# A change to a kernel

A Trainium2 kernel in Tile. Each change is traced through the code before it is run; then its result is given, and at the end why.

## The inputs

From the reference program:

~~~python
D_MODEL = 1024
BATCH = 1
SEQ = 512
DEPTH = 1
BRANCH_WIDTH = D_MODEL
N_BRANCH = 3
EPS = 1e-6
NEG_INF = -1e30
FORCED = 1e4
LRU_WIDTH = BRANCH_WIDTH
LRU_BLOCKS = 8
LRU_BLOCK = LRU_WIDTH // LRU_BLOCKS
CONV_WIDTH = 4
LRU_C = 8.0
NSA_HEADS = 16
NSA_KV_HEADS = 4
NSA_GROUP = NSA_HEADS // NSA_KV_HEADS
NSA_HEAD_DIM = BRANCH_WIDTH // NSA_HEADS
NSA_WIDTH = NSA_HEADS * NSA_HEAD_DIM
CMP_BLOCK = 32
CMP_STRIDE = 16
CMP_HIDDEN = 256
SLC_BLOCK = 64
SLC_TOP_N = 8
SLC_Q_BLOCK = 64
WINDOW = 256
Q_BLOCK = 128
GLA_HEADS = 4
GLA_KEY_WIDTH = D_MODEL // 2
GLA_VALUE_WIDTH = BRANCH_WIDTH
GLA_DK = GLA_KEY_WIDTH // GLA_HEADS
GLA_DV = GLA_VALUE_WIDTH // GLA_HEADS
GLA_GATE_RANK = 16
GLA_TAU = 16.0
GLA_CHUNK = 32
REL_BUCKETS = 32
REL_MAX_EXACT = 16
REL_MAX_DIST = 128
D_FF = -(-8 * D_MODEL // (3 * 256)) * 256
IN_WIDTH = sum(IN_SIZES)
kernel_name = "hybrid_rglru_nsa_gla_block"
_drawn_inputs = setup_inputs
def setup_inputs(seed: int = 0) -> dict:
    key = jax.random.key(seed)
    ks = jax.random.split(key, 20)
    f32 = jnp.float32
    def nrm(k, shape, scale):
        return jax.random.normal(k, shape, f32) * scale
    u = jax.random.uniform(ks[8], (DEPTH, LRU_WIDTH), f32, 0.9, 0.999)
    s = u ** (1.0 / LRU_C)
    return {
        "x": nrm(ks[0], (BATCH, SEQ, D_MODEL), 1.0),
        "rel_table": nrm(ks[1], (REL_BUCKETS, NSA_HEADS), 0.5),
        "norm_g": 1.0 + nrm(ks[2], (DEPTH, 4, D_MODEL), 0.05),
        "w_in": nrm(ks[3], (DEPTH, D_MODEL, IN_WIDTH), D_MODEL ** -0.5),
        "conv_w": nrm(ks[4], (DEPTH, CONV_WIDTH, LRU_WIDTH), CONV_WIDTH ** -0.5),
        "conv_b": nrm(ks[5], (DEPTH, LRU_WIDTH), 0.01),
        "lru_w_gates": nrm(ks[6], (DEPTH, 2, LRU_BLOCKS, LRU_BLOCK, LRU_BLOCK), LRU_BLOCK ** -0.5),
        "lru_b_gates": nrm(ks[7], (DEPTH, 2, LRU_WIDTH), 0.01),
        "lru_lambda": jnp.log(s) - jnp.log1p(-s),
        "cmp_pos": nrm(ks[9], (DEPTH, 2, CMP_BLOCK, NSA_HEAD_DIM), 0.1),
        "cmp_w1": nrm(ks[10], (DEPTH, 2, CMP_BLOCK * NSA_HEAD_DIM, CMP_HIDDEN), (CMP_BLOCK * NSA_HEAD_DIM) ** -0.5),
        "cmp_w2": nrm(ks[11], (DEPTH, 2, CMP_HIDDEN, NSA_HEAD_DIM), CMP_HIDDEN ** -0.5),
        "gla_wa2": nrm(ks[12], (DEPTH, GLA_GATE_RANK, GLA_KEY_WIDTH), GLA_GATE_RANK ** -0.5),
        "gla_ba": 1.0 + nrm(ks[13], (DEPTH, GLA_KEY_WIDTH), 0.5),
        "gla_norm": 1.0 + nrm(ks[14], (DEPTH, GLA_DV), 0.05),
        "w_branch": nrm(ks[15], (DEPTH, N_BRANCH, BRANCH_WIDTH, D_MODEL), BRANCH_WIDTH ** -0.5),
        "w_out": nrm(ks[16], (DEPTH, D_MODEL, D_MODEL), D_MODEL ** -0.5),
        "w_ffn_in": nrm(ks[17], (DEPTH, D_MODEL, 2 * D_FF), D_MODEL ** -0.5),
        "w_ffn_out": nrm(ks[18], (DEPTH, D_FF, D_MODEL), D_FF ** -0.5),
    }
def setup_inputs(seed=0):
    import zlib
    import numpy as np
    out = dict(_drawn_inputs(seed))
    spreads = {}
    factors = {'lru_b_gates': 31.647}
    for name, (base, spread) in spreads.items():
        noise = np.random.default_rng([zlib.crc32(name.encode()), seed]).standard_normal(out[name].shape)
        drawn = base * np.exp(spread * noise) if base else spread * noise
        out[name] = __import__('jax').numpy.asarray(drawn.astype(out[name].dtype))
    for name, factor in factors.items():
        out[name] = (out[name] * factor).astype(out[name].dtype)
    return out
~~~

## The kernel

This version passes the check below. Parts that the changes do not touch are left out, as marked.

~~~python
import math
from contextlib import ExitStack
import numpy as np
import concourse.bass as bass
import concourse.tile as tile
from concourse import mybir
from concourse._compat import with_exitstack
F32 = mybir.dt.float32
F32R = mybir.dt.float32r
I32 = mybir.dt.int32
AF = mybir.ActivationFunctionType
OP = mybir.AluOpType
AX = mybir.AxisListType
PSUM = bass.MemoryType.PSUM
DRAM = bass.MemoryType.DRAM
S, D, DFF = 512, 1024, 2816
TB = S // 128
# ... lines 18 to 20 left out
G, R, HD = 4, 4, 64
NCMP = 31
CH = 32
GELU_C = math.sqrt(2.0 / math.pi)
LRU_X, LRU_G, NSA_Q, NSA_KV = 0, 1024, 2048, 3072
NSA_GATE, GLA_Q, GLA_K, GLA_V, GLA_OG, GLA_LR, MERGE = 4608, 4656, 5168, 5680, 6704, 7728, 7744
INW = 10816
K_CMP, V_CMP, K_SLC, V_SLC, K_WIN, V_WIN = (NSA_KV + 256 * i for i in range(6))
JMAX = 511
# ... lines 30 to 38 stand in the diff
    n = np.maximum(dist, 0)
    nf = np.maximum(n, 16).astype(np.float32)
    large = 16 + (np.log(nf / np.float32(16)) / np.float32(math.log(8)) * np.float32(16)).astype(np.int32)
    return np.where(n < 16, n, np.minimum(large, 31))
def bias_select():
    d1 = JMAX - np.arange(LINE)
    d2 = WMAX - np.arange(WLINE)
    b1 = np.where(d1 >= 0, rel_bucket(d1), 32)
# ... lines 47 to 50 left out
def hybrid_block_kernel(ctx, tc, x, rel_table, norm_g, w_in, conv_w, conv_b, lru_w_gates, lru_b_gates,
# ... lines 52 to 54 left out
    v_, a_, g_, pe, sy = nc.vector, nc.scalar, nc.gpsimd, nc.tensor, nc.sync
    def dap(t, off, ap):
        return bass.AP(tensor=t.tensor, offset=t.offset + off, ap=[list(p) for p in ap])
    def f(t):
        return t.bitcast(F32)
    consts = ctx.enter_context(tc.tile_pool(name="consts", bufs=1))
    wpool = ctx.enter_context(tc.tile_pool(name="wpool", bufs=3))
    dram = ctx.enter_context(tc.tile_pool(name="dram", bufs=1, space=DRAM))
    state = {"lo": 0}
    def load_raw(aps, tag="wraw"):
        raw = wpool.tile([128, 1024], F32, name="wraw")
        for sel_, ap in aps:
            sy.dma_start(sel_(raw), ap)
        return raw
    def split_w(raw, lo_eng):
        hi = wpool.tile([128, 1024], F32R, name="whi")
        lo = wpool.tile([128, 1024], F32R, name="wlo")
        a_.copy(hi, raw)
        lo_eng.tensor_tensor(lo, raw, f(hi), op=OP.subtract)
        return hi, lo
    lo_engines = {"v": [v_], "g": [g_], "vg": [v_, g_]}
# ... lines 76 to 80 left out
    def piece(w, off, width, segs, kh):
        aps = []
        p = 0
        for c, n in segs:
            aps.append((lambda t, p=p, n=n: t.rearrange("p (k c) -> p k c", k=4)[:, :, p:p + n],
                        dap(w, off + kh * 512 * width + c, [[width, 128], [128 * width, 4], [1, n]])))
            p += n
        hi, lo = split_w(load_raw(aps), lo_eng())
        return hi.rearrange("p (k c) -> p k c", k=4), lo.rearrange("p (k c) -> p k c", k=4)
    def chunk(w, off, width, segs):
        return [piece(w, off, width, segs, kh) for kh in range(2)]
    def mm3(ps, lh, ll, rh, rl, first, last):
        pe.matmul(ps, lh, rh, start=first, stop=False)
# ... lines 94 to 114 stand in the diff
                mm3(ps[tb], ah[:, kk, t], al[:, kk, t], h[:, k], l[:, k],
                    kk == 0 and tb % 2 == 0, kk == 7 and tb % 2 == 1)
                if k % 2:
                    yield
    def gemm_t(ch, act, pools=None):
        ps = psum_t(pools)
        for kh in range(2):
            (h, l), (ah, al) = ch[kh], act
            for part_ in (h, l):
                for n in range(2):
                    c = slice(n * 128, n * 128 + 128)
                    for k in range(4):
                        kk = kh * 4 + k
                        pe.matmul(ps[n], part_[:, k, c], ah[:, kk], start=kk == 0 and part_ is h,
                                  stop=kk == 7 and part_ is l)
                        if part_ is h:
                            pe.matmul(ps[n], h[:, k, c], al[:, kk], start=False, stop=False)
        return ps
    def gemm_tok(ch, act):
        ps = psum_tok()
        for kh in range(2):
            for _ in steps_tok(ps, ch[kh], kh, act):
                pass
        return ps
    ident = consts.tile([128, 128], F32)
    ii = consts.tile([128, 64], F32)
    blkmask = consts.tile([128, 4], F32)
# ... lines 142 to 145 left out
    g_.memset(ident, 1.0)
    g_.affine_select(ident, ident, pattern=[[1, 128]], compare_op=OP.is_equal, fill=0.0, base=0, channel_multiplier=-1)
    v_.memset(cst[:, 0:1], EPS)
    v_.memset(cst[:, 1:2], 1.0)
    hp = ctx.enter_context(tc.tile_pool(name="hp", bufs=1))
    hh = hp.tile([128, 8, S], F32R, name="hh")
    hl = hp.tile([128, 8, S], F32R, name="hl")
    hT = (hh, hl)
    def rstd_of(ss, n, pool):
        w = ss.shape[1]
# ... lines 156 to 158 left out
        v_.tensor_scalar(m, ss, 1.0 / n, EPS, op0=OP.mult, op1=OP.add)
# ... lines 160 to 166 left out
        v_.tensor_scalar(t, t, -0.5, 1.5, op0=OP.mult, op1=OP.add)
        v_.tensor_tensor(r, r, t, op=OP.mult)
        return r
    def transpose_split(src, tb, dst, pool, tag):
        dh, dl = dst
        for q4 in range(2):
            ps = pool.tile([128, 4, 128], F32, name="tps", tag=tag)
            for j in range(4):
                ft = q4 * 4 + j
                pe.transpose(ps[:, j], src[:, ft * 128:(ft + 1) * 128], ident)
            o_h = dh[:, q4 * 4:q4 * 4 + 4, tb * 128:(tb + 1) * 128]
            o_l = dl[:, q4 * 4:q4 * 4 + 4, tb * 128:(tb + 1) * 128]
# ... lines 179 to 188 stand in the diff
    mo = tc.tile_pool(name="mo", bufs=1, side="right")
    mo_pool = mo.__enter__()
    line_d = dram.tile([16, LINE + WLINE], F32, name="line_d")
    with tc.tile_pool(name="pre", bufs=1) as pp:
        xts = [pp.tile([128, D], F32, name=f"xt{tb}") for tb in range(TB)]
        for tb in range(TB):
            sy.dma_start(xts[tb], x[0, tb * 128:(tb + 1) * 128, :])
        g8 = pp.tile([8, 128], F32, name="g8")
        a_.dma_start(g8, dap(norm_g, 0, [[128, 8], [1, 128]]))
        wz = pp.tile([128, 128], F32, name="wz")
        v_.memset(wz, 0.0)
        a_.activation(cst[:, 2:3], cst[:, 0:1], AF.Sqrt)
        gp8 = po.tile([128, 128], F32, name="gp8", tag="o")
        for i in range(WARM):
            pe.matmul(gp8, wz, wz, start=True, stop=True)
# ... lines 204 to 210 stand in the diff
            a_.activation(jk, xt, AF.Square, accum_out=ss)
            rs = rstd_of(ss, D, pp)
            v_.tensor_scalar(xt, xt, rs[:, 0:1], None, op0=OP.mult)
            for ft in range(8):
                pe.transpose(tps[ft][:, tb * 128:(tb + 1) * 128], xt[:, ft * 128:(ft + 1) * 128], ident)
        for ft in range(8):
            a_.activation(hh[:, ft], tps[ft], AF.Copy, scale=g0[:, ft:ft + 1])
            v_.scalar_tensor_tensor(hl[:, ft], tps[ft], g0[:, ft:ft + 1], f(hh[:, ft]), op0=OP.mult, op1=OP.subtract)
    def small_consts(pp):
        v_.tensor_tensor(ii, ident[:, 0:64], ident[:, 64:128], op=OP.add)
        b32 = pp.tile([128, 4], F32, name="b32")
        b32b = pp.tile([128, 4], F32, name="b32b")
        g_.iota(b32, pattern=[[-32, 4]], base=0, channel_multiplier=1, allow_small_or_imprecise_dtypes=True)
        v_.tensor_scalar(b32b, b32, 0.0, None, op0=OP.is_ge)
        v_.tensor_scalar(b32, b32, 32.0, None, op0=OP.is_lt)
        v_.tensor_tensor(blkmask, b32, b32b, op=OP.mult)
        pi = pp.tile([128, 1], F32, name="pi")
# ... lines 228 to 237 stand in the diff
        sy.dma_start(pr[32:40], dap(conv_b, 0, [[128, 8], [1, 128]]))
        sy.dma_start(pr[40:48], dap(lru_lambda, 0, [[128, 8], [1, 128]]))
        sy.dma_start(pr[48:64], dap(lru_b_gates, 0, [[128, 16], [1, 128]]))
        sy.dma_start(pr[64:68], dap(gla_ba, 0, [[128, 4], [1, 128]]))
        tb33 = pp.tile([33, 16], F32, name="tb33")
        v_.memset(tb33, NEG)
        sy.dma_start(tb33[0:32], rel_table)
        selt = []
        for c0, n in ((0, LINE), (LINE, WLINE)):
            t = pp.tile([33, n], F32, name="selt", tag="bias", bufs=NBIAS)
            sy.dma_start(t, sel[:, c0:c0 + n])
            selt.append(t)
        return ws, pr, tb33, selt
    def small_params(pp, ws, pr, tb33, selt):
        pps = pt.tile([128, 128], F32, name="pps", tag="pt")
        pe.transpose(pps, pr, ident)
        v_.tensor_copy(par, pps)
        for (c0, n), t in zip(((0, LINE), (LINE, WLINE)), selt):
            line = pp.tile([16, n], F32, name="line", tag="bias", bufs=NBIAS)
            for c in range(0, n, 512):
                m = min(512, n - c)
                lps = pt.tile([128, 512], F32, name="lps", tag="pt")
                pe.matmul(lps[:16, :m], tb33, t[:, c:c + m], start=True, stop=True)
                v_.tensor_copy(line[:, c:c + m], lps[:16, :m])
            sy.dma_start(line_d[:, c0:c0 + n], line)
    def small_proj(pp, ws):
        w2 = pp.tile([128, 8, 128], F32R, name="ws2", tag="p1", bufs=NP1)
        v_.tensor_copy(w2[:, :, 0:64], ws)
        v_.tensor_tensor(w2[:, :, 64:128], ws, f(w2[:, :, 0:64]), op=OP.subtract)
        sps = pa.tile([128, S], F32, name="sps", tag="a")
        for k in range(8):
            pe.matmul(sps, w2[:, k], hh[:, k], start=k == 0, stop=False)
            pe.matmul(sps, w2[:, k], hl[:, k], start=False, stop=k == 7)
        lr = pp.tile([16, S], F32, name="lr", tag="t_o", bufs=2)
        a_.copy(lr, sps[64:80])
        v_.tensor_tensor(lr, lr, sps[0:16], op=OP.add)
        v_.memset(f(smallT), 0.0)
        v_.tensor_copy(smallT[0:16], lr)
# ... lines 276 to 282 stand in the diff
        a_.activation(gates, gps[:, :, 16:64], AF.Sigmoid)
    actx = ExitStack()
    yb = yf.tile([128, 2, R, S], F32, name="yf")
    M = mo_pool.tile([128, 8, S], F32, name="M")
    w1s = [M.rearrange("p k (j c) -> p (k j) c", j=2), yb.rearrange("p g r (j c) -> p (g r j) c", j=2)]
    def load_w1(kind):
        for j8 in range(2):
            sy.dma_start(w1s[kind][:, j8 * 8:j8 * 8 + 8],
# ... lines 291 to 300 stand in the diff
            for gi in range(2):
                for u in range(2):
                    (a_.copy if u else v_.tensor_copy)(x2[u * 64:u * 64 + 64, 2 * gp + gi],
                                                       pv[gi * 64:gi * 64 + 64, :, u])
    def cmp_blocks(kind, x2):
        pos = par[:, 68 + 16 * kind:84 + 16 * kind]
        xp = []
        for jh in range(2):
            t = ap_.tile([128, 8, G, 32], F32, name="xp", tag="p1", bufs=NP1)
            v_.memset(t[:, :, :, 31:32], 0.0)
            for g in range(G):
                src = x2[:, g].rearrange("p (c j) -> p c j", j=8)
                v_.tensor_tensor(t[:, :, g, 0:31].rearrange("p j c -> p c j"), src[:, jh:jh + 31],
                                 pos[:, None, jh * 8:jh * 8 + 8].to_broadcast([128, 31, 8]), op=OP.add)
            xp.append(t)
        return xp
    def cmp_hid(kind, xp, hid, part):
        w1 = w1s[kind]
        for j4 in part:
            for hb in range(2):
                for jj in range(4):
                    j = j4 * 4 + jj
                    pe.matmul(hid[hb], w1[:, j, hb * 128:hb * 128 + 128],
                              xp[j // 8][:, j % 8].rearrange("p g c -> p (g c)"), start=j == 0, stop=j == 15)
# ... lines 325 to 331 stand in the diff
            a_.activation(sq, sq, AF.Tanh, scale=GELU_C)
            v_.scalar_tensor_tensor(ge[:, hb], sq, 1.0, hid[hb], op0=OP.add, op1=OP.mult)
        return ge
    def cmp_out(kind, ge):
        w2t = ap_.tile([128, 2, 128], F32, name="w2t")
        for d2 in range(2):
            sy.dma_start(w2t[:, :, d2 * 64:d2 * 64 + 64],
                         dap(cmp_w2, kind * 256 * 64, [[64, 128], [128 * 64, 2], [1, 64]]))
        if kind == 0:
            ps = pa.tile([128, 128], F32, name="kcps", tag="a")
            for hb in range(2):
# ... lines 343 to 374 stand in the diff
        def load():
            if len(pcs) < len(todo):
                jb, kh = todo[len(pcs)]
# ... lines 378 to 440 stand in the diff
            sl2, oc, ow = slice(S, S + 32 + nw), 0, 32
        else:
# ... lines 443 to 615 stand in the diff
    mp = mctx.enter_context(tc.tile_pool(name="mp", bufs=1))
    def split_y(src):
        yh = yp.tile([128, 8, S], F32R, name="yh")
        yl = yp.tile([128, 8, S], F32R, name="yl")
        for k in range(8):
            a_.copy(yh[:, k], src[:, k])
            v_.tensor_tensor(yl[:, k], src[:, k], f(yh[:, k]), op=OP.subtract)
        return yh, yl
    def branch_chunk(i, col):
        if i != 1:
            return chunk(w_branch, i * D * D, D, [(col, 256)])
        res = []
        for gp in range(2):
            aps = []
            for gi in range(2):
                aps.append((lambda t, gi=gi: t[gi * 64:gi * 64 + 64].rearrange("p (k c) -> p k c", k=4),
                            dap(w_branch, D * D + (gp * 512 + gi * 256) * D + col,
                                [[D, 64], [64 * D, 4], [1, 256]])))
            hi, lo = split_w(load_raw(aps), lo_eng())
            res.append((hi.rearrange("p (k c) -> p k c", k=4), lo.rearrange("p (k c) -> p k c", k=4)))
        return res
    def merge(i, Y, last=None, cs=range(4)):
        for c in cs:
            if i == 1:
                sgs = [M[:, 2 * c], M[:, 2 * c + 1]]
                for sg in sgs:
                    a_.activation(sg, sg, AF.Sigmoid)
            else:
                gch = chunk(w_in, 0, INW, [(MERGE + i * D + c * 256, 256)])
                sgs = [mp.tile([128, S], F32, name="sg", bufs=2) for _ in range(2)]
                for sg, ps in zip(sgs, gemm_t(gch, hT)):
                    a_.activation(sg, ps, AF.Sigmoid)
            for j, ps in enumerate(gemm_t(branch_chunk(i, c * 256), Y)):
                k = 2 * c + j
                v_.tensor_tensor(sgs[j], sgs[j], ps, op=OP.mult)
                if i == 1:
                    continue
                (v_ if last else g_).tensor_tensor(M[:, k], M[:, k], sgs[j], op=OP.add)
                if last:
                    a_.copy(last[0][:, k], M[:, k])
                    v_.tensor_tensor(last[1][:, k], M[:, k], f(last[0][:, k]), op=OP.subtract)
    lctx = ExitStack()
    lp = lctx.enter_context(tc.tile_pool(name="lru", bufs=1))
    ya = mp.tile([128, 8, S], F32, name="ya")
    wa = mp.tile([128, 512], F32R, name="wa", tag="sg", bufs=2)
    wr = mp.tile([16, 512], F32, name="wr", tag="sg", bufs=2)
    sy.dma_start(wr, gla_wa2[0])
    v_.memset(f(wa), 0.0)
    for r in (0, 64):
        a_.copy(wa[r:r + 16], wr)
    v_.tensor_tensor(wa[32:48], wr, f(wa[0:16]), op=OP.subtract)
    def log1p_small(e, pool, w):
# ... lines 668 to 670 left out
        v_.tensor_scalar(u, e, 1.0, None, op0=OP.add)
        a_.activation(l, u, AF.Ln)
        v_.tensor_scalar(u, u, -1.0, None, op0=OP.add)
        v_.tensor_scalar(m, u, 0.0, None, op0=OP.is_equal)
        v_.tensor_tensor(u, u, m, op=OP.add)
        v_.reciprocal(u, u)
        v_.tensor_tensor(u, u, l, op=OP.mult)
        v_.tensor_tensor(u, u, m, op=OP.max)
        v_.tensor_tensor(u, u, e, op=OP.mult)
# ... lines 680 to 685 left out
    v_.tensor_tensor(e8, sn8, lam, op=OP.min)
    a_.activation(e8, e8, AF.Exp)
    l8 = log1p_small(e8, lp, 8)
    v_.scalar_tensor_tensor(sp8, sn8, 0.0, l8, op0=OP.max, op1=OP.add)
    v_.tensor_scalar(sn8, sp8, -8.0, None, op0=OP.mult)
    v_.tensor_scalar(sp8, sp8, 8.0, None, op0=OP.mult)
    def lru_x(cp):
        xch_ = chunk(w_in, 0, INW, [(LRU_X + cp * 256, 256)])
        cts = (2 * cp, 2 * cp + 1)
# ... lines 695 to 697 left out
        for j, ps in enumerate(gemm_t(xch_, hT)):
# ... lines 699 to 702 left out
            v_.tensor_scalar(xc[:, j], xa[:, 3:], w(3), par[:, 32 + cts[j]:33 + cts[j]], op0=OP.mult, op1=OP.add)
# ... lines 704 to 711 left out
        for kk in range(2):
# ... lines 713 to 717 left out
        v_.tensor_tensor(gwl, raw, f(gwh), op=OP.subtract)
        ga = lp.tile([128, 2, S], F32, name="ga", bufs=2)
        for j, ps in enumerate(gemm_t(gch_, hT)):
# ... lines 721 to 733 left out
        g_.tensor_tensor(g2, ga, ga, op=OP.mult)
        v_.tensor_scalar(g2, g2, 0.044715, 1.0, op0=OP.mult, op1=OP.add)
        g_.tensor_tensor(g2, g2, ga, op=OP.mult)
        for j, ct in enumerate(cts):
            a_.activation(th[:, j], rr[:, j], AF.Tanh, scale=sp8[:, ct:ct + 1])
        a_.activation(g2, g2, AF.Tanh, scale=GELU_C)
        for j, ct in enumerate(cts):
            a_.activation(rr[:, j], rr[:, j], AF.Exp, scale=sn8[:, ct:ct + 1])
        g_.tensor_tensor(ii_, ii_, xc, op=OP.mult)
        a2 = lp.tile([128, 2, S], F32, name="a2")
        v_.tensor_tensor(a2, rr, rr, op=OP.mult)
        v_.scalar_tensor_tensor(a2, a2, 1.0, th, op0=OP.add, op1=OP.mult)
        a_.activation(a2, a2, AF.Sqrt)
        v_.tensor_tensor(ii_, ii_, a2, op=OP.mult)
        v_.scalar_tensor_tensor(ga, g2, 1.0, ga, op0=OP.add, op1=OP.mult)
# ... lines 749 to 752 left out
    for cp in range(4):
# ... lines 754 to 763 left out
    gp_ = gctx.enter_context(tc.tile_pool(name="gla", bufs=1))
# ... lines 765 to 783 left out
        ps = pa.tile([128, S], F32, name="zps", tag="a") if h < 2 else pt.tile([128, S], F32, name="zps", tag="pt")
# ... lines 785 to 788 left out
        a_.activation(e, ps, AF.Abs, bias=ba)
        v_.tensor_scalar(m, ps, ba, 0.0, op0=OP.add, op1=OP.min)
        zs.append((e, m))
    for e, m in zs:
        a_.activation(e, e, AF.Exp, scale=-1.0)
    for e, m in zs:
        a_.activation(e, e, AF.Ln, bias=cst[:, 1:2])
    for h, (e, m) in enumerate(zs):
        g_.tensor_tensor(e, m, e, op=OP.subtract)
        v_.tensor_tensor_scan(BB[h], cmask, e, 0.0, op0=OP.mult, op1=OP.add)
    merge(1, Yb, cs=ZC)
    def gla_head(h, Yc):
# ... lines 801 to 807 left out
        a_.activation(eb, B, AF.Exp, scale=1 / 16)
        a_.activation(en, B, AF.Exp, scale=-1 / 16)
        g_.tensor_tensor(ee.rearrange("p (n c) -> p n c", c=CH), Bc[:, :, 31:32].to_broadcast([128, 16, CH]), Bc,
                         op=OP.subtract)
        a_.activation(ee, ee, AF.Exp, scale=1 / 16)
        d = eb.rearrange("p (b n c) -> p b n c", b=4, c=CH)[:, :, :, 31]
        QT = gp_.tile([128, 4, 7, CH], F32, name="qt")
        QS = gp_.tile([128, 4, 4, CH], F32, name="qs")
# ... lines 816 to 820 left out
        v_.tensor_tensor(KT, psk, en, op=OP.mult)
        v_.tensor_tensor(KE, psk, ee, op=OP.mult)
# ... lines 823 to 835 left out
        ps = pa.tile([128, 4, 128], F32, name="atps", tag="a")
# ... lines 837 to 853 left out
        for tb, ps in enumerate(gemm_tok(vch, hT)):
            a_.copy(V[:, tb], ps)
        tps = pt.tile([128, 3, 128], F32, name="kst", tag="pt")
# ... lines 857 to 860 left out
        ST = gp_.tile([128, 3, 256], F32, name="st")
# ... lines 862 to 881 left out
        for tb, ps in enumerate(gemm_tok(och, hT)):
            sg = gp_.tile([128, 256], F32, name="gsg", bufs=2)
# ... lines 884 to 912 left out
    def wo_piece(i):
        hf, c, kh = i // 4, i // 2 % 2, i % 2
# ... lines 915 to 924 left out
    def wo_use(ps, i, tb):
        t = slice(tb * 128, tb * 128 + 128)
        c, kh = i // 2 % 2, i % 2
# ... lines 928 to 934 left out
        for hf, ps in enumerate(pss):
# ... lines 936 to 948 left out
    def wo_psum():
        return [pg.tile([128, 512], F32, name="gps", tag="g") for _ in range(2)]
    h2 = [hp.tile([128, 8, S], F32R, name=n) for n in ("hh", "hl")]
    wo = []
    pss = [wo_psum(), wo_psum()]
    for i in range(8):
        wo.append(wo_piece(i))
        for tb in range(2):
            wo_use(pss[tb][i // 4], i, tb)
    mixes = [out_norm(tb, pss[tb]) for tb in range(2)]
    for tb in (2, 3):
        ps = wo_psum()
# ... lines 961 to 967 left out
    c0, c1 = ffn_chunk(0), ffn_chunk(1)
    pss = [[pg.tile([128, S], F32, name="gps", tag="g") for _ in range(2)] for _ in range(2)]
# ... lines 970 to 988 left out
    fp = ctx.enter_context(tc.tile_pool(name="ffn", bufs=1))
    NF = DFF // 128
    ah = fp.tile([128, NF, S], F32R, name="ah")
    al = fp.tile([128, NF, S], F32R, name="al")
    def ffn_act(j, ps, pu):
        sg = fp.tile([128, S], F32, name="fsg", bufs=2)
        a_.activation(sg, ps, AF.Silu)
        v_.tensor_tensor(sg, sg, pu, op=OP.mult)
# ... lines 997 to 1003 left out
    with tc.tile_pool(name="facc", bufs=1, space=PSUM) as fa, tc.tile_pool(name="fin", bufs=1) as fi:
# ... lines 1005 to 1021 left out
        for hf in range(2):
# ... lines 1023 to 1030 left out
        for tb in range(TB):
# ... lines 1032 to 1044 left out
_INS = ['x', 'rel_table', 'norm_g', 'w_in', 'conv_w', 'conv_b', 'lru_w_gates', 'lru_b_gates', 'lru_lambda', 'cmp_pos', 'cmp_w1', 'cmp_w2', 'gla_wa2', 'gla_ba', 'gla_norm', 'w_branch', 'w_out', 'w_ffn_in', 'w_ffn_out']
_OUTS = [((1, 512, 1024), 'float32')]
def kernel(**inputs):
# ... lines 1048 to 1053 left out
    feed = [(name, inputs[name]) for name in _INS] + [("sel", bias_select())]
    for name, a in feed:
        a = np.ascontiguousarray(a)
        arrays[f"in_{name}_dram"] = a
        args.append(nc.dram_tensor(f"in_{name}_dram", a.shape, _mybir.dt.from_np(a.dtype), kind="ExternalInput").ap())
    for i, (shape, dtype) in enumerate(_OUTS):
        dt = _mybir.dt.from_np(np.dtype(dtype))
        args.append(nc.dram_tensor(f"out_{i}_dram", shape, dt, kind="ExternalOutput").ap())
# ... lines 1062 to 1065 left out
~~~

## The check

Each version is built for the chip and then run in the instruction-level simulator with its race detector on. The run must end, and the outputs must be finite and agree with the reference within bounds. A version can fail by a data race, a semaphore race, a deadlock, NaN or inf, wrong values, a read of memory that it has not written, or a refusal by the build. The simulator fills memory that was never written with NaN and refuses most reads of bytes that still belong to an earlier tile. Tile gives a tile its slot at its first write; tiles of one tag take their slots in the order in which the code first writes them, while other ready work may be reordered; a deadlock over slots is found when the kernel is built.

## Change 1, to the kernel above

~~~diff
--- before.py
+++ after.py
@@ -30,9 +30,9 @@
 LINE = 640
 WARM = 14
 ZC = (2, 3)
-ORDER = "sos"
-RATE = [0.8, 0.8, 0.8, 0.8]
-NBIAS, NP1, NP2 = 4, 4, 3
+QORD = (0, 3, 1, 2)
+RATE = 4.6
+NQ, NP1, NP2, NPSB, NBIAS = 4, 3, 3, 5, 4
 WMAX = 383
 WLINE = 512
 def rel_bucket(dist):
@@ -94,21 +94,21 @@
         pe.matmul(ps, lh, rl, start=False, stop=False)
         pe.matmul(ps, ll, rh, start=False, stop=last)
     def psum_t(pools=None):
-        return [p.tile([128, S], F32, name="gps", tag=t) for p, t in (pools or ((pg, "g"), (pg, "g")))]
+        return [p.tile([128, S], F32, name="gps", tag=t) for p, t in (pools or gpools)]
     def psum_tok():
-        ps = [pg.tile([128, 2, 256], F32, name="gps", tag="g") for _ in range(2)]
+        ps = [p.tile([128, 2, 256], F32, name="gps", tag=t) for p, t in gpools]
         return [ps[tb // 2][:, tb % 2] for tb in range(TB)]
-    def steps_t(ps, pc_, kh, act):
-        (h, l), (ah, al) = pc_, act
-        for n in range(2):
-            c = slice(n * 128, n * 128 + 128)
+    def steps_t(ps, pcs, n, act):
+        ah, al = act
+        c = slice(n * 128, n * 128 + 128)
+        for kh, (h, l) in enumerate(pcs):
             for k in range(4):
-                mm3(ps[n], h[:, k, c], l[:, k, c], ah[:, kh * 4 + k], al[:, kh * 4 + k],
+                mm3(ps, h[:, k, c], l[:, k, c], ah[:, kh * 4 + k], al[:, kh * 4 + k],
                     kh + k == 0, kh * 4 + k == 7)
                 yield
-    def steps_tok(ps, pc_, kh, act):
+    def steps_tok(ps, pc_, kh, act, tbs=range(TB)):
         (h, l), (ah, al) = pc_, act
-        for tb in range(TB):
+        for tb in tbs:
             t = slice(tb * 128, tb * 128 + 128)
             for k in range(4):
                 kk = kh * 4 + k
@@ -179,10 +179,11 @@
             a_.copy(o_h, ps)
             v_.tensor_tensor(o_l, ps, f(o_h), op=OP.subtract)
     psum_ctx = ExitStack()
-    pg = psum_ctx.enter_context(tc.tile_pool(name="pg", bufs=2, space=PSUM))
-    pa = psum_ctx.enter_context(tc.tile_pool(name="pa", bufs=3, space=PSUM))
+    pg = psum_ctx.enter_context(tc.tile_pool(name="pg", bufs=1, space=PSUM))
+    pa = psum_ctx.enter_context(tc.tile_pool(name="pa", bufs=4, space=PSUM))
     pt = psum_ctx.enter_context(tc.tile_pool(name="pt", bufs=2, space=PSUM))
     po = psum_ctx.enter_context(tc.tile_pool(name="po", bufs=1, space=PSUM))
+    gpools = [(pg, "g"), (po, "o")]
     smallT = consts.tile([128, S], F32R)
     gates = consts.tile([128, TB, 48], F32)
     yf = ctx.enter_context(tc.tile_pool(name="yf", bufs=1, side="right"))
@@ -204,7 +205,7 @@
         pe.transpose(gp8[:, 0:8], g8, ident[0:8, 0:8])
         v_.tensor_copy(g0, gp8[:, 0:8])
         tps = [p.tile([128, S], F32, name="tps", tag=t) for p, t in
-               ((pg, "g"), (pg, "g"), (pt, "pt"), (pt, "pt"), (pa, "a"), (pa, "a"), (pa, "a"), (po, "o"))]
+               ((pg, "g"), (pa, "a"), (pt, "pt"), (pt, "pt"), (pa, "a"), (pa, "a"), (pa, "a"), (po, "o"))]
         for tb, xt in enumerate(xts):
             ss = pp.tile([128, 1], F32, name=f"ss{tb}")
             jk = pp.tile([128, D], F32, name="jk")
@@ -228,10 +229,10 @@
         g_.iota(pi, pattern=[[0, 1]], base=96, channel_multiplier=-1, allow_small_or_imprecise_dtypes=True)
         v_.tensor_scalar(validc, pi, 0.0, None, op0=OP.is_ge)
     def small_inputs(pp):
-        ws = pp.tile([128, 8, 64], F32, name="ws", tag="psb", bufs=3)
+        ws = pp.tile([128, 8, 64], F32, name="ws", tag="psb", bufs=NPSB)
         sy.dma_start(ws[:, :, 0:16], dap(w_in, GLA_LR, [[INW, 128], [128 * INW, 8], [1, 16]]))
         sy.dma_start(ws[:, :, 16:64], dap(w_in, NSA_GATE, [[INW, 128], [128 * INW, 8], [1, 48]]))
-        pr = pp.tile([128, 128], F32, name="pr", tag="psb", bufs=3)
+        pr = pp.tile([128, 128], F32, name="pr", tag="psb", bufs=NPSB)
         v_.memset(pr, 0.0)
         sy.dma_start(pr[68:100], dap(cmp_pos, 0, [[128, 32], [1, 128]]))
         sy.dma_start(pr[0:32], dap(conv_w, 0, [[128, 32], [1, 128]]))
@@ -276,7 +277,7 @@
         v_.tensor_copy(smallT[32:48], lr)
         v_.tensor_tensor(smallT[64:80], lr, f(smallT[0:16]), op=OP.subtract)
         gps = pt.tile([128, TB, 64], F32, name="gtps", tag="pt")
-        srev = pp.tile([128, TB, 128], F32, name="srev", tag="psb", bufs=3)
+        srev = pp.tile([128, TB, 128], F32, name="srev", tag="psb", bufs=NPSB)
         v_.tensor_copy(srev, sps.rearrange("p (b c) -> p b c", b=TB)[:, :, ::-1])
         for tb in range(TB):
             pe.matmul(gps[:, tb], srev[:, tb], ii, start=True, stop=True)
@@ -291,10 +292,11 @@
                          dap(cmp_w1, kind * 2048 * 256 + j8 * 1024 * 256, [[256, 128], [128 * 256, 8], [1, 256]]))
     ap_ = actx.enter_context(tc.tile_pool(name="att", bufs=1))
     KW = 2 * S + 64
-    KH = [ap_.tile([128, 2, KW], F32R, name=f"kh{i}") for i in range(2)]
+    KH = [ap_.tile([128, KW], F32R, name=f"kh{i}") for i in range(2)]
     KL = [ap_.tile([128, KW], F32R, name=f"kl{i}") for i in range(2)]
     VV = [ap_.tile([128, TB, 256], F32, name=f"vv{i}") for i in range(2)]
-    VC = [ap_.tile([64, 2, HD], F32, name=f"vc{i}") for i in range(G)]
+    VC = ap_.tile([128, G, HD], F32, name="vc")
+    PC = [ap_.tile([128, 128], F32, name=f"pc{i}") for i in range(TB)]
     def cmp_in(ch, x2):
         for gp, ps in enumerate(gemm_t(ch, hT)):
             pv = ps.rearrange("p (t u) -> p t u", u=2)
@@ -325,7 +327,7 @@
     def cmp_mlp(kind, hid):
         ge = ap_.tile([128, 2, 128], F32, name="ge", tag="t_o", bufs=2)
         for hb in range(2):
-            sq = ap_.tile([128, 128], F32, name="gsq", tag="psb", bufs=3)
+            sq = ap_.tile([128, 128], F32, name="gsq", tag="psb", bufs=NPSB)
             a_.activation(sq, hid[hb], AF.Square)
             v_.tensor_scalar(sq, sq, 0.044715, 1.0, op0=OP.mult, op1=OP.add)
             v_.tensor_tensor(sq, sq, hid[hb], op=OP.mult)
@@ -343,32 +345,18 @@
                 pe.matmul(ps, w2t[:, hb], ge[:, hb], start=hb == 0, stop=hb == 1)
             pv = ps.rearrange("p (g c) -> p g c", g=G)
             for gp in range(2):
-                for c0 in (S, 2 * S + 32):
-                    o = KH[gp][:, :, c0:c0 + 32]
-                    a_.mul(o, pv[:, 2 * gp:2 * gp + 2], 0.5)
-                    for gi in range(2):
-                        r = slice(gi * 64, gi * 64 + 64)
-                        v_.scalar_tensor_tensor(KL[gp][r, c0:c0 + 32], pv[r, 2 * gp + gi], 0.5, f(o[r, gi]),
-                                                op0=OP.mult, op1=OP.subtract)
+                for gi in range(2):
+                    r = slice(gi * 64, gi * 64 + 64)
+                    o, o2 = [t[r].rearrange("p (u c) -> p u c", u=2)[:, :, S:] for t in (KH[gp], KL[gp])]
+                    src = pv[r, 2 * gp + gi][:, None, :].to_broadcast([64, 2, 32])
+                    a_.mul(o, src, 0.5)
+                    v_.scalar_tensor_tensor(o2, src, 0.5, f(o), op0=OP.mult, op1=OP.subtract)
         else:
-            ps = pa.tile([64, G, HD], F32, name="vcps", tag="a")
-            gr = ap_.tile([128, 2, G, 2, 32], F32, name="gr", tag="p1", bufs=NP1)
+            ps = pa.tile([128, HD], F32, name="vcps", tag="a")
             for hb in range(2):
-                v_.tensor_copy(gr[:, hb], ge[:, hb].rearrange("p (g c) -> p g c", g=G)[:, :, None, :]
-                               .to_broadcast([128, G, 2, 32]))
-            for g in range(G):
-                for hb in range(2):
-                    pe.matmul(ps[:, g], gr[:, hb, g].rearrange("p r c -> p (r c)"), w2t[:, hb, 0:64],
-                              start=hb == 0, stop=hb == 1)
-            for g in range(G):
-                v_.scalar_tensor_tensor(VC[g], ps[:, g][:, None, :].to_broadcast([64, 2, HD]), 0.5,
-                                        blkmask[0:64, 0:2, None].to_broadcast([64, 2, HD]),
-                                        op0=OP.mult, op1=OP.mult)
-    def job(segs, evac, tok=False):
-        return segs, evac, tok
-    def do(jb):
-        segs, evac, tok = jb
-        evac((gemm_tok if tok else gemm_t)(chunk(w_in, 0, INW, segs), hT))
+                pe.matmul(ps, ge[:, hb], w2t[:, hb, 0:64], start=hb == 0, stop=hb == 1)
+            v_.scalar_tensor_tensor(VC, ps[:, None, :].to_broadcast([128, G, HD]), 0.5,
+                                    blkmask[:, :, None].to_broadcast([128, G, HD]), op0=OP.mult, op1=OP.mult)
     def feed(jobs):
         todo = [(jb, kh) for jb in jobs for kh in range(2)]
         pcs = []
@@ -378,63 +366,79 @@
                 pcs.append(piece(w_in, 0, INW, jb[0], kh))
         load()
         load()
+        load()
         yield
-        for i, (jb, kh) in enumerate(todo):
-            segs, evac, tok = jb
-            if kh == 0:
-                ps = psum_tok() if tok else psum_t()
-            load()
-            yield from (steps_tok if tok else steps_t)(ps, pcs[i], kh, hT)
-            if kh:
-                evac(ps)
+        for i, (segs, evac, tok) in enumerate(jobs):
+            two = pcs[2 * i:2 * i + 2]
+            for n in range(2):
+                ps = pg.tile([128, S], F32, name="gps", tag="g")
+                if tok:
+                    pv = ps.rearrange("p (b c) -> p b c", b=2)
+                    tbs = (2 * n, 2 * n + 1)
+                    both = {tb: pv[:, tb % 2] for tb in tbs}
+                    st = (steps_tok(both, two[kh], kh, hT, tbs) for kh in range(2))
+                    for kh, it in enumerate(st):
+                        yield from it
+                        if n:
+                            load()
+                else:
+                    for k, _ in enumerate(steps_t(ps, two, n, hT)):
+                        yield
+                        if n and k % 4 == 3:
+                            load()
+                evac(ps, n)
+    def k_evac(gp):
+        def evac(ps, n):
+            c = slice((0, S + 32)[n], (S, 2 * S + 32)[n])
+            a_.copy(KH[gp][:, c], ps)
+            v_.tensor_tensor(KL[gp][:, c], ps, f(KH[gp][:, c]), op=OP.subtract)
+        return evac
     def k_job(gp):
-        def evac(pss):
-            for c0, ps in zip((0, S + 32), pss):
-                for gi in range(2):
-                    r, r2 = slice(gi * 64, gi * 64 + 64), slice(64 - gi * 64, 128 - gi * 64)
-                    o = KH[gp][:, gi, c0:c0 + S]
-                    a_.copy(o[r], ps[r])
-                    v_.tensor_copy(o[r2], ps[r])
-                    v_.tensor_tensor(KL[gp][r, c0:c0 + S], ps[r], f(o[r]), op=OP.subtract)
-        return job([(K_SLC + gp * 128, 128), (K_WIN + gp * 128, 128)], evac)
+        return [(K_SLC + gp * 128, 128), (K_WIN + gp * 128, 128)], k_evac(gp), False
     def v_job(gp):
-        def evac(pss):
-            for tb, ps in enumerate(pss):
-                a_.copy(VV[gp][:, tb], ps)
-        return job([(V_SLC + gp * 128, 128), (V_WIN + gp * 128, 128)], evac, True)
+        def evac(ps, n):
+            a_.copy(VV[gp][:, 2 * n:2 * n + 2], ps.rearrange("p (b c) -> p b c", b=2) if len(ps.shape) == 2 else ps)
+        return [(V_SLC + gp * 128, 128), (V_WIN + gp * 128, 128)], evac, True
     qs_ = {}
-    def q_job(g):
-        gi = g % 2
-        rh, rl = slice(gi * 64, gi * 64 + 64), slice(64 - gi * 64, 128 - gi * 64)
-        def evac(pss):
-            q = qs_[g] = ap_.tile([128, R, S], F32R, name="q", bufs=2)
-            for j, ps in enumerate(pss):
-                for u in range(2):
-                    s = ps[u * 64:u * 64 + 64].rearrange("p (b c) -> p b c", b=TB)[:, :, ::-1]
-                    qv = q[:, 2 * j + u].rearrange("p (b c) -> p b c", b=TB)
-                    a_.mul(qv[rh], s, HD ** -0.5)
-                    v_.scalar_tensor_tensor(qv[rl], s, HD ** -0.5, f(qv[rh]), op0=OP.mult, op1=OP.subtract)
-        return job([(NSA_Q + g * 256, 256)], evac)
+    def q_job(gp, r2):
+        def evac(ps, n):
+            q = qs_[gp, 2 * r2 + n] = ap_.tile([128, 2, S], F32R, name="q", bufs=NQ)
+            src = ps.rearrange("p (b c) -> p b c", b=TB)[:, :, ::-1]
+            qh, ql = [q[:, i].rearrange("p (b c) -> p b c", b=TB) for i in range(2)]
+            a_.mul(qh, src, HD ** -0.5)
+            v_.scalar_tensor_tensor(ql, src, HD ** -0.5, f(qh), op0=OP.mult, op1=OP.subtract)
+        return [(NSA_Q + (2 * gp + gi) * 256 + r * 64, 64) for r in (2 * r2, 2 * r2 + 1) for gi in range(2)], evac, False
     def gate_job(c):
-        def evac(pss):
-            for j, ps in enumerate(pss):
-                (v_.tensor_copy if j else a_.copy)(M[:, 2 * c + j], ps)
-        return job([(MERGE + D + c * 256, 256)], evac)
+        def evac(ps, n):
+            (v_.tensor_copy if n else a_.copy)(M[:, 2 * c + n], ps)
+        return [(MERGE + D + c * 256, 256)], evac, False
+    def do(jb):
+        segs, evac, tok = jb
+        ch = chunk(w_in, 0, INW, segs)
+        if tok:
+            ps = [p.tile([128, 2, 256], F32, name="gps", tag=t) for p, t in gpools]
+            both = [ps[tb // 2][:, tb % 2] for tb in range(TB)]
+            for kh in range(2):
+                for _ in steps_tok(both, ch[kh], kh, hT):
+                    pass
+        else:
+            ps = gemm_t(ch, hT)
+        for n in range(2):
+            evac(ps[n], n)
     state["ev"] = 0
-    def load_bias(g, r, tile_=None):
-        h = g * R + r
-        b = ap_.tile([128, S + 384], F32, name="bias", bufs=NBIAS) if tile_ is None else tile_
-        base = h * (LINE + WLINE)
-        sy.dma_start(b[:, 0:S], dap(line_d, base, [[1, 128], [1, S]]))
-        sy.dma_start(b[:, S:S + 384], dap(line_d, base + LINE, [[1, 128], [1, 384]]))
-        biases[g, r] = b
+    def load_bias(gp, r):
+        for gi in range(2):
+            b = ap_.tile([128, S + 384], F32, name="bias", bufs=NBIAS)
+            base = ((2 * gp + gi) * R + r) * (LINE + WLINE)
+            sy.dma_start(b[:, 0:S], dap(line_d, base, [[1, 128], [1, S]]))
+            sy.dma_start(b[:, S:S + 384], dap(line_d, base + LINE, [[1, 128], [1, 384]]))
+            biases[gp, r, gi] = b
     def dims(qb):
         nw = min(qb + 1, 3) * 128
         return (qb + 1) * 128, nw, (qb + 1) * 128 - nw
-    def att_scores(g, qb, rp, ppp):
-        gp, gi = divmod(g, 2)
-        half = slice(gi * 64, gi * 64 + 64)
-        kh, kl, q = KH[gp][:, gi], KL[gp], qs_[g]
+    HALF = [slice(gi * 64, gi * 64 + 64) for gi in range(2)]
+    def att_scores(gp, r, qb):
+        kh, kl, q = KH[gp], KL[gp], qs_[gp, r]
         n1, nw, k0 = dims(qb)
         qs = slice(qb * 128, qb * 128 + 128)
         if qb < 3:
@@ -443,173 +447,146 @@
             sl2, oc, ow = slice(S + 32 + k0, S + 64 + k0 + nw), nw, 0
         n2 = nw + 32
         nv = 8 * qb + 7
-        r0 = 2 * rp
         p1 = ap_.tile([128, 2, S], F32, name="p1", bufs=NP1)
         p2 = ap_.tile([128, 2, 384], F32, name="p2", bufs=NP2)
-        pc = ap_.tile([128, 2, 32], F32, name="pc", bufs=3)
+        pc = PC[qb]
         mx = ap_.tile([128, 3, 2], F32, name="mx", bufs=3)
         sm = ap_.tile([128, 3, 2], F32, name="sm", bufs=3)
         sc = ap_.tile([128, 3, 2], F32, name="sc", bufs=3)
-        g_.memset(pc, 0.0)
-        for j in range(2):
-            r = r0 + j
-            s1 = pa.tile([128, S], F32, name="s1", tag="a")
-            s2 = pa.tile([128, S], F32, name="s2", tag="a")
-            for s, sl, n in ((s1, slice(0, n1), n1), (s2, sl2, n2)):
-                pe.matmul(s[:, :n], q[:, r, qs], kh[:, sl], start=True, stop=False)
-                pe.matmul(s[:, :n], q[half, r, qs], kl[half, sl], start=False, stop=True)
-            b = biases[g, r]
-            for br, o, s, bb in (
-                    (1, p1[:, j, :n1], s1[:, :n1], b[:, S - n1:S]),
-                    (2, p2[:, j, :nw], s2[:, ow:ow + nw], b[:, S + 384 - nw:S + 384]),
-                    (0, pc[:, j, :nv], s2[:, oc:oc + nv], b[:, 415 - 128 * qb:512:16])):
+        s1, s2 = [[pa.tile([128, S], F32, name=nm, tag="a") for _ in range(2)] for nm in ("s1", "s2")]
+        for s, sl, n in ((s1, slice(0, n1), n1), (s2, sl2, n2)):
+            for i, (qp, kk) in enumerate(((0, kh), (0, kl), (1, kh))):
+                for gi, h in enumerate(HALF):
+                    pe.matmul(s[gi][:, :n], q[h, qp, qs], kk[h, sl], start=i == 0, stop=i == 2)
+        pcv = [pc[:, (2 * gp + gi) * 32:(2 * gp + gi) * 32 + nv] for gi in range(2)]
+        for br in (1, 2, 0):
+            for gi in range(2):
+                b = biases[gp, r, gi]
+                o, s, bb = {1: (p1[:, gi, :n1], s1[gi][:, :n1], b[:, S - n1:S]),
+                            2: (p2[:, gi, :nw], s2[gi][:, ow:ow + nw], b[:, S + 384 - nw:S + 384]),
+                            0: (pcv[gi], s2[gi][:, oc:oc + nv], b[:, 415 - 128 * qb:512:16])}[br]
                 v_.tensor_tensor_reduce(o, s, bb, scale=-1.0, scalar=3e38, op0=OP.add, op1=OP.min,
-                                        accum_out=mx[:, br, j:j + 1])
-                a_.activation(o, o, AF.Exp, scale=-1.0, bias=mx[:, br, j:j + 1], accum_out=sm[:, br, j:j + 1])
-            yield
+                                        accum_out=mx[:, br, gi:gi + 1])
+                a_.activation(o, o, AF.Exp, scale=-1.0, bias=mx[:, br, gi:gi + 1], accum_out=sm[:, br, gi:gi + 1])
         v_.reciprocal(sc, sm)
-        v_.tensor_tensor(sc, sc, gates[:, qb].rearrange("p (b h) -> p b h", b=3)
-                         [:, :, g * R + r0:g * R + r0 + 2], op=OP.mult)
+        h0 = 2 * gp * R + r
+        v_.tensor_tensor(sc, sc, gates[:, qb].rearrange("p (b h) -> p b h", b=3)[:, :, h0:h0 + R + 1:R], op=OP.mult)
         if qb == 0:
             v_.tensor_scalar(sc[:, 0], sc[:, 0], validc[:, 0:1], None, op0=OP.mult)
-        for j in range(2):
-            v_.tensor_scalar(p1[:, j, :n1], p1[:, j, :n1], sc[:, 1, j:j + 1], None, op0=OP.mult)
-        w_ = p2[:, :, :nw]
-        g_.tensor_tensor(w_, w_, sc[:, 2][:, :, None].to_broadcast([128, 2, nw]), op=OP.mult)
-        v_.tensor_tensor(pc[:, :, :nv], pc[:, :, :nv], sc[:, 0][:, :, None].to_broadcast([128, 2, nv]), op=OP.mult)
-        ppp.extend((p1, p2, pc))
-        yield
-    opss = {}
-    def att_out(g, qb, rp, ppp):
-        gp, gi = divmod(g, 2)
-        p1, p2, pc = ppp
+        for o, br, n in ((p1[:, :, :n1], 1, n1), (p2[:, :, :nw], 2, nw)):
+            g_.tensor_tensor(o, o, sc[:, br][:, :, None].to_broadcast([128, 2, n]), op=OP.mult)
+        po_ = pc[:, 2 * gp * 32:2 * gp * 32 + 64].rearrange("p (g c) -> p g c", g=2)[:, :, :nv]
+        v_.tensor_tensor(po_, po_, sc[:, 0][:, :, None].to_broadcast([128, 2, nv]), op=OP.mult)
+        return p1, p2, pc
+    def att_turn(gp, r, qb, probs, out):
+        p1, p2, pc = probs
         n1, nw, k0 = dims(qb)
-        r0 = 2 * rp
-        if rp == 0:
-            opss[0] = po.tile([128, R, 128], F32, name="ops", tag="o")
-        ops = opss[0]
-        left = [("s", kb) for kb in range(qb + 1)] + ([("c", 0)] if qb < 3 else [])
-        right = [("w", kb) for kb in range(k0 // 128, qb + 1)] + [("c", 1)]
-        def tr(i):
-            both = [(hf, lst[i], i, len(lst)) for hf, lst in ((0, left), (1, right)) if i < len(lst)]
+        blocks = [("s", kb) for kb in range(qb + 1)] + [("w", kb) for kb in range(k0 // 128, qb + 1)] + [("c", 0)]
+        for u in range(0, len(blocks), 2):
             tps = pt.tile([128, 2, 2, 128], F32, name="ptp", tag="pt")
-            psb = ap_.tile([128, 2, 2, 128], F32, name="psb", bufs=3)
-            for hf, (kind, kb), _, _ in both:
+            psb = ap_.tile([128, 2, 2, 128], F32, name="psb", bufs=NPSB)
+            w = 0
+            for j, (kind, kb) in enumerate(blocks[u:u + 2]):
                 if kind == "c":
-                    if hf:
-                        pe.transpose(tps[0:64, 1, 0], pc.rearrange("p r c -> p (r c)"), ident)
-                    continue
-                src = p1[:, :, kb * 128:kb * 128 + 128] if kind == "s" else \
-                    p2[:, :, kb * 128 - k0:kb * 128 - k0 + 128]
-                for j in range(2):
-                    pe.transpose(tps[:, hf, j], src[:, j], ident)
+                    pe.transpose(tps[:, j, 0], pc, ident)
+                    w += 128
+                else:
+                    src = p1[:, :, kb * 128:kb * 128 + 128] if kind == "s" else \
+                        p2[:, :, kb * 128 - k0:kb * 128 - k0 + 128]
+                    for gi in range(2):
+                        pe.transpose(tps[:, j, gi], src[:, gi], ident)
+                    w += 256
+                out.append((kind, kb, psb[:, j]))
             state["ev"] += 1
             cp = a_.copy if state["ev"] % EV == 0 else v_.tensor_copy
-            if both[-1][1][0] != "c":
-                cp(psb, tps)
-            else:
-                if both[0][1][0] != "c":
-                    cp(psb[:, 0], tps[:, 0])
-                v_.tensor_copy(psb[0:64, 1, 0], tps[0:64, 1, 0])
-            return both, psb
-        def pv(both, psb):
-            for hf, (kind, kb), i_, n_ in both:
-                oo = ops[hf * 64:hf * 64 + 64, r0:r0 + 2]
-                last = rp == 1 and i_ == n_ - 1
+            cp(psb.rearrange("p j g c -> p (j g c)")[:, :w], tps.rearrange("p j g c -> p (j g c)")[:, :w])
+            yield
+    opss = {}
+    def att_out(gp, r, qb, blocks):
+        first, last = qb == QORD[0], qb == QORD[-1]
+        if first:
+            opss[0] = po.tile([128, S], F32, name="ops", tag="o")
+        ops = opss[0]
+        for i, (kind, kb, p) in enumerate(blocks):
+            for gi, h in enumerate(HALF):
                 if kind == "c":
-                    js = (kb,) if qb < 3 else (0, 1)
-                    for j in js:
-                        pe.matmul(oo[:, j], VC[g][:, j], psb[0:64, 1, 0], start=False, stop=last and j == js[-1])
+                    v, m = VC[:, 2 * gp + gi], p[:, 0]
                 else:
                     c = (0 if kind == "s" else 128) + gi * 64
-                    pe.matmul(oo, VV[gp][:, kb, c:c + 64], psb[:, hf], start=rp == 0 and i_ == 0, stop=last)
-        n = max(len(left), len(right))
-        t = tr(0)
-        for i in range(n):
-            nxt = tr(i + 1) if i + 1 < n else None
-            yield
-            pv(*t)
-            t = nxt
-        if rp == 1:
-            half = slice(gi * 64, gi * 64 + 64)
-            t_o = ap_.tile([64, R, 128], F32, name="t_o", bufs=2)
-            a_.copy(t_o, ops[64:128])
-            v_.tensor_tensor(yb[half, gp, :, qb * 128:qb * 128 + 128], ops[0:64, :, ::-1], t_o[:, :, ::-1], op=OP.add)
-    x2 = ap_.tile([128, 2, G, S // 2], F32, name="x2", tag="q", bufs=2)
+                    v, m = VV[gp][:, kb, c:c + 64], p[:, gi]
+                pe.matmul(ops[h, qb * 128:qb * 128 + 128], v, m, start=first and i == 0,
+                          stop=last and i == len(blocks) - 1)
+        if last:
+            v_.tensor_copy(yb[:, gp, r].rearrange("p (b c) -> p b c", b=TB),
+                           ops.rearrange("p (b c) -> p b c", b=TB)[:, :, ::-1])
+    x2 = [ap_.tile([128, G, S // 2], F32, name="x2", tag="q", bufs=NQ) for _ in range(2)]
     ck = chunk(w_in, 0, INW, [(K_CMP, 256)])
     ws, pr, tb33, selt = small_inputs(ap_)
     load_w1(0)
     small_consts(ap_)
-    cmp_in(ck, x2[:, 0])
+    cmp_in(ck, x2[0])
     small_params(ap_, ws, pr, tb33, selt)
     hids = [[pa.tile([128, 128], F32, name="hid", tag="a") for _ in range(2)]]
-    cmp_in(chunk(w_in, 0, INW, [(V_CMP, 256)]), x2[:, 1])
+    cmp_in(chunk(w_in, 0, INW, [(V_CMP, 256)]), x2[1])
     load_w1(1)
-    xp0 = cmp_blocks(0, x2[:, 0])
+    xp0 = cmp_blocks(0, x2[0])
     cmp_hid(0, xp0, hids[0], (0, 1))
     do(k_job(0))
     cmp_hid(0, xp0, hids[0], (2, 3))
     biases = {}
-    for r in range(R):
+    for r in range(2):
         load_bias(0, r)
     ge0 = cmp_mlp(0, hids[0])
-    xp1 = cmp_blocks(1, x2[:, 1])
+    xp1 = cmp_blocks(1, x2[1])
     do(v_job(0))
     cmp_out(0, ge0)
     hids.append([pa.tile([128, 128], F32, name="hid", tag="a") for _ in range(2)])
     cmp_hid(1, xp1, hids[1], (0, 1))
-    do(q_job(0))
+    do(q_job(0, 0))
     cmp_hid(1, xp1, hids[1], (2, 3))
     ge1 = cmp_mlp(1, hids[1])
     small_proj(ap_, ws)
     cmp_out(1, ge1)
     cfg["lo"] = "g"
-    Mf = M.rearrange("p k t -> p (k t)")
-    for r in range(R):
-        load_bias(1, r, Mf[:, r * 896:r * 896 + 896])
-    work = feed([q_job(1), k_job(1), q_job(2), v_job(1), q_job(3)] + [gate_job(c) for c in range(4)])
+    for t in PC:
+        g_.memset(t, 0.0)
+    work = feed([q_job(0, 1), k_job(1), v_job(1), q_job(1, 0), q_job(1, 1)] + [gate_job(c) for c in range(4)])
     next(work)
-    quota = [0.0]
-    def filler(rate):
-        def fill():
-            quota[0] += rate
-            while quota[0] >= 1:
-                quota[0] -= 1
+    its = [(gp, r, qb) for gp in range(2) for r in range(R) for qb in QORD]
+    probs, turned = {}, {}
+    quota = 0.0
+    with tc.manual_schedule(engines={mybir.EngineType.PE}):
+        for i in range(len(its) + 2):
+            if i < len(its):
+                gp, r, qb = its[i]
+                probs[i] = att_scores(*its[i])
+                if qb == QORD[-1] and gp * R + r + 2 < 2 * R:
+                    load_bias(*divmod(gp * R + r + 2, R))
+            if i >= 2:
+                att_out(*its[i - 2], turned.pop(i - 2))
+            quota += RATE
+            n = int(quota)
+            quota -= n
+            for _ in range((n + 1) // 2):
                 next(work, None)
-        return fill
-    prev = None
-    for g in range(G):
-        fill = filler(RATE[g])
-        for qb in range(TB):
-            for rp in range(2):
-                ppp = []
-                sg = att_scores(g, qb, rp, ppp)
-                og = att_out(*prev) if prev else iter(())
-                for st in ORDER:
-                    next(sg if st == "s" else og, None)
-                    fill()
-                for _ in og:
-                    fill()
-                for _ in sg:
-                    pass
-                prev = (g, qb, rp, ppp)
-                if g == 0 and qb == 3:
-                    for r in (2 * rp, 2 * rp + 1):
-                        load_bias(2, r)
-                if g == 2 and qb == 3:
-                    for r in (2 * rp, 2 * rp + 1):
-                        load_bias(3, r)
-    fill = filler(2)
-    for _ in att_out(*prev):
-        fill()
-    for _ in work:
-        pass
+            n -= (n + 1) // 2
+            if 0 < i <= len(its):
+                turned[i - 1] = []
+                for _ in att_turn(*its[i - 1], probs.pop(i - 1), turned[i - 1]):
+                    if n:
+                        n -= 1
+                        next(work, None)
+            for _ in range(n):
+                next(work, None)
+        for _ in work:
+            pass
     actx.close()
     cfg["lo"] = "vg"
     mctx = ExitStack()
     psum_ctx.close()
     psum_ctx = ExitStack()
     pg = psum_ctx.enter_context(tc.tile_pool(name="pg2", bufs=4, space=PSUM))
+    gpools = [(pg, "g"), (pg, "g")]
     pa = psum_ctx.enter_context(tc.tile_pool(name="pa2", bufs=2, space=PSUM))
     pt = psum_ctx.enter_context(tc.tile_pool(name="pt2", bufs=2, space=PSUM))
     yp = mctx.enter_context(tc.tile_pool(name="yp", bufs=1))
~~~

### Trace

**Step 1. The hunks.**
- Constants: `NQ=4, NP1=3, NP2=3, NPSB=5, NBIAS=4`, scalar `RATE=4.6`, `QORD=(0,3,1,2)`.
- PSUM helpers: `gpools`; `steps_t` takes one bank and both pieces; `steps_tok` takes `tbs`.
- PSUM pools: pg 1, pa 4, pt 2, po 1; the first `tps` list.
- Tag `psb` goes to 5 buffers. KH loses a dimension; VC becomes one tile; four persistent PC tiles are added.
- `cmp_out`: KH/KL compressed columns, `vcps` `[128, HD]`.
- `feed`: three preloads, one pg bank per half job; new evacuations, `do`, `load_bias`.
- Attention: pairs of kv heads, `att_turn`, `att_out` with one `ops` bank per (gp, r), PE under `manual_schedule`.

**Step 2. PSUM banks.** 1+4+2+1 = 8. The first `tps` list takes g once, a four times, pt twice, o once. All eight are live together and each tag has that many slots. `gp8` on "o" is read by the `g0` copy before `tps[7]` is written.

**Step 3. Does the layout of K match q?** `q_job` lists segments r-major, gi-minor, 64 columns each, so half n holds r = 2*r2+n with gi on partitions 0-63 and 64-127. `k_job` segments of 128 columns put kv heads 2gp and 2gp+1 on the same halves. Scores use `q[h, qp, qs]` and `kk[h, sl]`, giving qh·kh + qh·kl + ql·kh. These are the same three products that the stacked q gave.

In `cmp_out`, KW = 1088 split by u=2 gives 544 per part. `[:, :, S:]` is columns 512..543 and 1056..1087, that is S..S+32 and 2S+32..2S+64. `k_evac` fills 0..511 and 544..1055. Every column of KH and KL has one writer. For qb=3, `slice(S+32+k0, S+64+k0+nw)` ends at 1088, inside.

**Step 4. Score banks and row tiles.** The two heads use different PE rows (0-63, 64-127), and the Trainium skill's PSUM page says different row tiles may not access one bank at the same time. Here `s[0]` and `s[1]` are separate tiles of pa, one bank each, and start falls on i==0 in each. That closes the collision.

**Step 5. Compressed branch.** `vcps` has partition g*32+c from `ge`, and `VC` multiplies it by `blkmask[p, g]`, which is 1 for 0 <= p-32g < 32. PC holds group g in columns 32g..32g+31, transposed to the same partitions. Could other groups leak in? During gp=0, groups 2 and 3 are zero from `g_.memset(t, 0.0)`. During gp=1, groups 0 and 1 hold finite old probabilities multiplied by an exact zero. nv = 8qb+7 is at most 31, and PC[qb] always has the same qb, so columns past nv keep the memset zero. No NaN source remains.

**Step 6. Transposes and copies.** Block counts are qb=0: 3, 1: 5, 2: 7, 3: 8. With odd counts "c" is alone at j=0, w=128. For qb=3 it is at j=1 with w=256+128=384, which ends exactly at (j=1, g=0). The copy never reads an unwritten quarter, and `att_out` reads only `p[:, 0]` for "c".

**Step 7. The shared `ops` bank.** Start is set at qb=0, i=0 for each gi. By the skill's PSUM page it clears the bits of the whole bank on the quadrants written: 0-1 for gi=0, 2-3 for gi=1. M is 64, so quadrants are whole. Then qb=3, 1, 2 write new columns with start false; their bits are clear, so the first block overwrites and the later ones add. No second start comes before `last`, and the `yb` copy follows with all four column blocks written. Its `::-1` undoes the reversal in q. Each of the eight (gp, r) slices of `yb` is written.

**Step 8. `feed` by hand.** Pieces 0, 1, 2 are loaded. Job 0 takes pieces 0, 1. In n=1, k=3 is the last use of piece 0, then piece 3 loads into the third-previous slot; after k=7 piece 4 replaces piece 1. Job 1 finds 2 and 3; job 2 finds 4 and 5 (piece 5 and 6 come in job 1). The tok job also loads two, after each kh of n=1. Three wpool buffers suffice. The lazy `st` is consumed within its own trip, so `two`, `n` and `tbs` are right. tok start falls on even tb only, once per bank.

**Step 9. Is every operand produced in time?** Each job has 16 yields, at 4.6 per iteration. q(0,2), (0,3): about i=3, needed at 8 and 12. K and V of gp=1: 48 units, about i=10, needed at 16. q(1,0), q(1,1): by i=14, needed at 16 and 20. q(1,2), q(1,3): by i=18, needed at 24 and 28. 144 units end near i=31 of 34.

**Step 10. Slots against the fixed PE order.**
- q, four slots: x2 ×2, q(0,0), q(0,1); q(0,2) and q(0,3) take the x2 slots, freed by `cmp_blocks`. q(1,0) at about i=12 needs q(0,0), last read at i=3. q(1,3) at about i=17 needs q(0,3), last read at i=15.
- psb: `att_out(i-2)` precedes `att_turn(i-1)`, which needs at most 4 of 5.
- p1, p2: tile i needs i-3, transposed in iteration i-2. xp0, xp1 and ws2 fit three slots, since `cmp_hid(0, ..., (2, 3))` comes before xp1.
- bias: two pairs; the next pair is loaded after the last scores (qb=2) of the old pair.
- pg: one bank; each evacuation is emitted before the next half's first matmul, and the q slots it needs were released by earlier work.
- po: the `yb` copy is emitted before the next (gp, r) writes; `feed` does not use po.
Every release is earlier in program order than the claim, so no cycle appears.

**Step 11. Operands and space.** The gpsimd products touch p1 and p2 in SBUF only. `k_evac`, `q_job` and `cmp_out` give the vector engine one PSUM input each, with matching start partitions. The gates slice `h0:h0+R+1:R` ends at most at 16 and picks h0 and h0+4. Per partition: KH −8704, VC −1024, old pc −768, PC +2048, p1 −4096, psb +4096, q unchanged. The net falls.

**Step 12. What is not visible.** Uses of `steps_t` or `job` in left-out lines cannot be checked, and how `manual_schedule` behaves is not checked here. In the printed code, the later `gpools` rebinding reaches `psum_t` through the closure.

**Step 13. Weighing.** No fault was found. The riskiest new access is the start-false accumulation of four qb column blocks in one `ops` bank; `start=first and i == 0`, applied once per pair of quadrants, closes it. A remaining risk is a slot deadlock under the fixed PE order, which the counts in step 10 do not show. The forecast is that the version passes.

Verdict before the run: it passes the check (chance of passing: 82 in 100).

### Result

The version passed the check. It also gave the right result on a Trainium2 chip.

## Why change 1 passed

A near version read memory that it had not written, or went out of bounds:

~~~text
RuntimeError: Attempt to read data for sbuf tensor kh0_247 (id: 45) accessed memory that's potentially conflicting with
  - xt1_104 (line 194, id: 18)
~~~

From that version to this one:

~~~diff
--- before.py
+++ after.py
@@ -348,5 +348,5 @@
                 for gi in range(2):
                     r = slice(gi * 64, gi * 64 + 64)
-                    o, o2 = [t[r, S:2 * S + 64].rearrange("p (u c) -> p u c", u=2)[:, :, 0:32] for t in (KH[gp], KL[gp])]
+                    o, o2 = [t[r].rearrange("p (u c) -> p u c", u=2)[:, :, S:] for t in (KH[gp], KL[gp])]
                     src = pv[r, 2 * gp + gi][:, None, :].to_broadcast([64, 2, 32])
                     a_.mul(o, src, 0.5)
~~~

The copies of the compressed keys could most easily have broken. `KW = 2 * S + 64` is 1088, so `t[r].rearrange("p (u c) -> p u c", u=2)` gives two parts of 544, and `[:, :, S:]` selects columns 512 to 543 and 1056 to 1087. `k_evac` writes 0 to 511 and 544 to 1055. Together they cover all 1088 columns once. For qb=3, `slice(S + 32 + k0, S + 64 + k0 + nw)` is 672 to 1087 and includes the second copy.

The near version sliced `S:2 * S + 64` first: 576 columns, parts of 288. `[:, :, 0:32]` then hit 512 to 543 and 800 to 831. Columns 1056 to 1087 had no writer, and in `KH[0]` and `KL[0]` columns 800 to 831, window keys that `k_evac` had already written, were overwritten. The message names a read of `kh0_247` conflicting with `xt1_104`, a tile of the closed `pre` pool. The reader is not named; likely it is the first qb=3 `s2` score matmul of gp=0. The differing line is the only one between the two versions.

The deciding rule, that every byte a matmul reads must have a writer in its own tile, comes from the message and the check; the column arithmetic comes from the code. The near version on a chip: not run.

The trace in hindsight. Step 3 decided it: it worked out 544 per part and the ranges 512..543 and 1056..1087, the second of which the near version missed, then added `k_evac`'s ranges. Step 13 named another access, the `ops` accumulation, as riskiest; that was a ranking, and step 7's reasoning for it stands. Recounted: blocks 3, 5, 7, 8; 16 yields for each of nine jobs, 144 in all; `KH` falls by 8704 bytes. The pass settles step 12's doubts about `manual_schedule` and unseen uses of `steps_t` or `job`, and step 13's about a slot deadlock. Step 12 alone rested on left-out lines, and said so. The chip result also bears out the bank sharing in `ops`.

To carry over. When a change writes two separated column ranges through one slice and rearrange, compute the part length after the slice and list the resulting columns beside every other writer, so that each column a later matmul reads has a writer.
